# A change to a kernel

A Trainium2 kernel in raw Bass. Each change is traced through the code before it is run; then its result is given, and at the end why.

## The inputs

From the reference program:

~~~python
D_MODEL = 2048
BATCH = 1
SEQ = 256
DEPTH = 1
MIX_WIDTH = D_MODEL
DIFF_WIDTH = MIX_WIDTH // 2
SB_WIDTH = MIX_WIDTH - DIFF_WIDTH
DIFF_HEADS = 4
DIFF_QK_DIM = DIFF_WIDTH // (2 * DIFF_HEADS)
DIFF_V_DIM = 2 * DIFF_QK_DIM
SB_HEADS = 8
SB_HEAD_DIM = SB_WIDTH // SB_HEADS
D_FF = ((8 * D_MODEL // 3 + 255) // 256) * 256
ROPE_THETA = 500000.0
ROPE_DIM = DIFF_QK_DIM // 4
Q_BLOCK = 128
EPS = 1e-5
DIFF_QK_COLS = DIFF_HEADS * DIFF_QK_DIM
DIFF_V_COLS = DIFF_HEADS * DIFF_V_DIM
IN_COLS = 4 * DIFF_QK_COLS + DIFF_V_COLS + 3 * SB_WIDTH
kernel_name = "hybrid_diffattn_stickbreaking_macaron"
_drawn_inputs = setup_inputs
def setup_inputs(seed: int = 0) -> dict:
    key = jax.random.key(seed)
    ks = jax.random.split(key, 24)
    f32 = jnp.float32
    nrm = lambda k, shape, s: jax.random.normal(k, shape, f32) * s
    gain = lambda k, n: 1.0 + 0.01 * jax.random.normal(k, (DEPTH, n), f32)
    return {
        "x": jax.random.normal(ks[0], (BATCH, SEQ, D_MODEL), f32),
        "ffn1_norm": gain(ks[1], D_MODEL),
        "ffn1_w_gate": nrm(ks[2], (DEPTH, D_MODEL, D_FF), D_MODEL ** -0.5),
        "ffn1_w_up": nrm(ks[3], (DEPTH, D_MODEL, D_FF), D_MODEL ** -0.5),
        "ffn1_w_down": nrm(ks[4], (DEPTH, D_FF, D_MODEL), D_FF ** -0.5),
        "mix_norm": gain(ks[5], D_MODEL),
        "w_in": nrm(ks[6], (DEPTH, D_MODEL, IN_COLS), D_MODEL ** -0.5),
        "q_norm": gain(ks[7], DIFF_QK_DIM),
        "k_norm": gain(ks[8], DIFF_QK_DIM),
        "lambda_q1": nrm(ks[9], (DEPTH, DIFF_QK_DIM), 0.1),
        "lambda_k1": nrm(ks[10], (DEPTH, DIFF_QK_DIM), 0.1),
        "lambda_q2": nrm(ks[11], (DEPTH, DIFF_QK_DIM), 0.1),
        "lambda_k2": nrm(ks[12], (DEPTH, DIFF_QK_DIM), 0.1),
        "subln": gain(ks[13], DIFF_V_DIM),
        "w_out": nrm(ks[14], (DEPTH, MIX_WIDTH, D_MODEL), MIX_WIDTH ** -0.5),
        "ffn2_norm": gain(ks[15], D_MODEL),
        "ffn2_w_gate": nrm(ks[16], (DEPTH, D_MODEL, D_FF), D_MODEL ** -0.5),
        "ffn2_w_up": nrm(ks[17], (DEPTH, D_MODEL, D_FF), D_MODEL ** -0.5),
        "ffn2_w_down": nrm(ks[18], (DEPTH, D_FF, D_MODEL), D_FF ** -0.5),
        "final_norm": gain(ks[19], D_MODEL),
    }
def setup_inputs(seed=0):
    import zlib
    import numpy as np
    out = dict(_drawn_inputs(seed))
    spreads = {}
    factors = {'ffn1_norm': 8.0,
     'mix_norm': 5.838,
     'q_norm': 23.653,
     'k_norm': 23.969,
     'lambda_q1': 3.513,
     'subln': 64.0,
     'ffn2_norm': 44.51,
     'final_norm': 33.894,
     'lambda_q2': 6.841,
     'lambda_k2': 3.734}
    for name, (base, spread) in spreads.items():
        noise = np.random.default_rng([zlib.crc32(name.encode()), seed]).standard_normal(out[name].shape)
        drawn = base * np.exp(spread * noise) if base else spread * noise
        out[name] = __import__('jax').numpy.asarray(drawn.astype(out[name].dtype))
    for name, factor in factors.items():
        out[name] = (out[name] * factor).astype(out[name].dtype)
    return out
~~~

## The kernel

This version passes the check below. Parts that the changes do not touch are left out, as marked.

~~~python
from contextlib import ExitStack
import concourse.bass as bass
from concourse import mybir
F32 = mybir.dt.float32
F32R = mybir.dt.float32r
ALU = mybir.AluOpType
ACT = mybir.ActivationFunctionType
AX_X = mybir.AxisListType.X
P = 128
STRIP = 256
EPS = 1e-5
LAMBDA_INIT = 0.2
# ... lines 13 to 21 left out
def columns(table):
    at, out = 0, {}
    for name, n in table.items():
        out[name] = (at, at + n)
        at += n
    return out, at
def hybrid_layer(nc, x_t, params, consts, ffn1_gate, ffn1_up, ffn1_down, w_in, w_out,
# ... lines 29 to 31 left out
    T = x_t.shape[2]
    KB = D // P
    NS = D // STRIP
# ... lines 35 to 40 left out
    at = 0
    for n in (8, 8, FF // STRIP - 16):
        ff_parts.append((at, n))
        at += n
    def plan_ffn(gate, up, down, norm_in, norm_out):
        nonlocal s, g, r, part_at, moved_at
        for part, (f0, n) in enumerate(ff_parts):
            phases.append({"kind": "ffn_in", "s0": s, "g0": g, "bodies": n // 2, "kn": HALF_K, "f0": f0 // 2,
# ... lines 49 to 55 left out
            if last and norm_out == NORM_FINAL:
                phases.append({"kind": "residual", "bodies": NS // 2, "kn": n, **common})
                s, r = s + NS, r + NS
            else:
                common["last_moved"] = moved_at
                turns = last or (part == 1 and norm_out == NORM_FINAL)
                phases.append({"kind": "wide", "kn": HALF_K, "chunks": n // 2, "first": part == 0, "turns": turns,
# ... lines 63 to 67 left out
    phases.append({"kind": "mix", "s0": s, "bodies": 12, "kn": HALF_K})
    s += 24
    phases.append({"kind": "wide", "kn": HALF_K, "chunks": 4, "first": True, "turns": True, "moved": moved_at,
# ... lines 71 to 73 left out
    for n, ph in enumerate(phases):
        ph["after"] = phases[n - 1] if n else None
        ph["next_kn"] = phases[n + 1]["kn"] if n + 1 < len(phases) else None
    mix_s0 = next(ph["s0"] for ph in phases if ph["kind"] == "mix")
# ... lines 78 to 80 left out
    for p in range(2):
        for t in range(4):
            mix_strips.append(("diff_qk", 4 * p + t, (t * QK) // STRIP + p))
        for h in range(2):
            mix_strips.append(("diff_v", 2 * p + h, (4 * QK) // STRIP + 2 * p + h))
# ... lines 86 to 88 left out
    for kind, p in (("q", 0), ("k", 0), ("v", 0), ("q", 1), ("k", 1), ("v", 1),
                    ("q", 2), ("k", 2), ("q", 3), ("k", 3), ("v", 2), ("v", 3)):
        mix_strips.append(sb(kind, p))
    pe_steps = [(3, "norm", NORM_MIX), (4, "norm_spread", NORM_MIX)]
# ... lines 93 to 107 stand in the diff
    qk_bank = lambda n: 5 if n % 2 == 0 else 4
    banks_of = lambda step: str(qk_bank(step[1])) if step[0] == "qk_turn" else bank_sets[step[0]]
    order = [("norm", 0), ("rope", 0), ("x_turn", 0)] + [e[1:] for e in pe_steps]
    order += [("x_turn", 1), ("norm", NORM_FFN2), ("norm", NORM_FINAL), ("norm_spread", NORM_FINAL)]
    before = {}
    for n, step in enumerate(order):
        before[step] = {next(e for e in reversed(order[:n]) if b in banks_of(e))
                        for b in banks_of(step) if any(b in banks_of(e) for e in order[:n])}
    with ExitStack() as ctx:
        def sbuf(name, shape, dt=F32):
            return ctx.enter_context(nc.sbuf_tensor(name, [P, *shape], dt))
        def sem(name):
            return ctx.enter_context(nc.semaphore(name))
# ... lines 121 to 141 left out
        rest_gain = sbuf("rest_gain", [2])
        eps_mean = sbuf("eps_mean", [2, 2])
        subln_gain = sbuf("subln_gain", [2])
# ... lines 145 to 149 left out
        qk = sbuf("qk", [4, 2, T])
# ... lines 151 to 155 left out
        normed = sbuf("normed", [2, 2, T])
        silu_out = normed[:, :, :, :].rearrange("p t a n -> p t (a n)")
        h_blocks = h_split[:, :, :, :, :].rearrange("p (i s) k h t -> p i (s k) h t", s=2)
# ... lines 159 to 165 stand in the diff
        sum_weights = sbuf("sum_weights", [2, P], F32R)
        soft_split = sbuf("soft_split", [2, 2, 384], F32R)
        head_sq = sbuf("head_sq", [2, 4])
# ... lines 169 to 182 left out
        delta = [qk[:, 2 * i:2 * i + 2, :, :].rearrange("p h b n -> p h (b n)") for i in range(2)] + \
                [v[:, :, :, :].rearrange("p b h n -> p b (h n)"), flat(prob[:, 0:3, :], 0)]
        first_squares = [qk[:, st, :, :] for st in range(4)] + [head_out[:, h, :, :] for h in range(2)] + \
                        [squares[:, h, :, :] for h in range(2)]
        psum = ctx.enter_context(nc.psum_tensor("psum", [P, 8, 512], F32))
# ... lines 188 to 250 left out
        qk_normed = sem("qk_normed")
        qk_turned = sem("qk_turned")
        qk_ready = sem("qk_ready")
# ... lines 254 to 259 left out
        turned = sem("turned")
        turn_copied = sem("turn_copied")
        values_done = sem("values_done")
        out_squared = sem("out_squared")
# ... lines 264 to 269 stand in the diff
        diff_ready = sem("diff_ready")
        sb_scores_done = sem("sb_scores_done")
        sb_abs = sem("sb_abs")
        sb_z = sem("sb_z")
# ... lines 274 to 296 left out
        bank_freed = {
            "lambda": lambda n: (lam_exped, 1), "norm": lambda n: (norm_mean, n + 1),
            "norm_spread": lambda n: (norm_ready, 1), "rope": lambda n: (rope_ready, 1), "x_turn": lambda n: (res_done, 4 * n + 4), "qk_turn": lambda n: (qk_ready, n + 1),
            "scores": lambda n: (scored, n + 1),
            "turn": lambda n: (turn_copied, n + 1), "values": lambda n: (out_normed, n + 1),
# ... lines 302 to 337 left out
        def _(sp):
            moves = {}
            for ph in phases:
                source = weights_of(ph)
                def group_chunk(i, j):
                    c = 2 * ph["s0"] + 8 * i + j
                    sp.wait_ge(lo_made, 2 * c + 2 + 2 * (isinstance(c, int) and c == 6))
                    dst = w_raw[:, j % 4, :].rearrange("p (k n) -> p k n", n=2 * STRIP)
                    side_by_side = ph is phases[0] and isinstance(i, int) and i == 0
                    sp.dma_start(dst, source(i, j // 2 + 4 * (j % 2) if side_by_side else j)).then_inc(landed[j % 4], 16)
                def move_turned(count, quarters=4):
                    sp.wait_ge(hidden_32, count)
                    for q in range(quarters):
# ... lines 351 to 361 stand in the diff
                        group_chunk(i, j)
                        at_first = isinstance(i, int) and i == 0
                        if j == 5 and not at_first:
                            move_turned(ph["moved"] + i)
# ... lines 366 to 368 left out
                def wide_chunks(i):
                    for q in range(ph["chunks"]):
                        c = 2 * ph["s0"] + ph["chunks"] * i + q
                        sp.wait_ge(lo_made, 2 * c + 2)
                        dst = w_raw[:, c % 4, :].rearrange("p (k n) -> p k n", n=2 * STRIP)
                        sp.dma_start(dst, source(i, q)).then_inc(landed[c % 4], 16)
                        for count in moves.pop(c, ()):
                            move_turned(count, 3 if ph["g0"] is not None and ph["all_moved"] and count == ph["last_moved"] else 4)
                    if ph["turns"] and (i < 3 or ph["norm"] is None):
                        moves.setdefault(2 * ph["s0"] + ph["chunks"] * (i + 1) + 4, []).append(ph["moved"] + i + 1)
                def four_chunks(i):
                    for j in range(4):
                        c = 2 * ph["s0"] + 4 * i + j
                        sp.wait_ge(lo_made, 2 * c + 2)
                        if ph["kind"] == "mix" and 2 * i < WIDE:
                            dst = w_raw[:, j, :].rearrange("p (k s n) -> p k s n", s=2, n=STRIP)
                            for h, done in enumerate((wide_landed[j], landed[j])):
                                sp.dma_start(dst[:, :, h, :], source(i, j)(h)).then_inc(done, 16)
                            for count in moves.pop(c, ()):
                                move_turned(count)
# ... lines 389 to 394 stand in the diff
                    for i in range(ph["bodies"]):
                        four_chunks(i)
                elif ph is phases[0]:
                    for k in range(4):
                        sp.dma_start(x_res[:, k // 2, k % 2, :], x_t[:, k, :]).then_inc((x_landed if k % 2 else x_block_landed)[k // 2], 16)
                        for w in range(2):
                            dst = w_raw[:, w, :].rearrange("p (k n) -> p k n", n=2 * STRIP)
                            sp.dma_start(dst[:, k:k + 1, :], source(0, 4 * w)[:, k:k + 1, :]).then_inc(
                                landed[w] if k == 3 else piece_landed[2 * k + w], 16)
                    for j in range(2, 8, 2):
                        for st in range(j, j + 2):
                            sp.dma_start(x_res[:, st, :, :], x_t[:, 2 * st:2 * st + 2, :]).then_inc(x_landed[st], 16)
                        if j == 2:
                            dst = w_raw[:, 2, :].rearrange("p (k n) -> p k n", n=2 * STRIP)
                            for h, done in enumerate((half_landed, landed[2])):
                                sp.dma_start(dst[:, 2 * h:2 * h + 2, :], source(0, 1)[:, 2 * h:2 * h + 2, :]).then_inc(done, 16)
# ... lines 411 to 413 left out
                        if j == 2:
                            sp.dma_start(const_sb[:, 0:FIRST_CONSTS], consts[:, 0:FIRST_CONSTS]).then_inc(norm_consts_landed, 16)
                    sp.dma_start(const_sb[:, FIRST_CONSTS:], consts[:, FIRST_CONSTS:]).then_inc(consts_landed, 16)
                    with sp.Fori(1, ph["bodies"]) as i:
                        group_chunks(i)
                elif ph["kind"] == "ffn_in":
                    loop(sp, ph["bodies"], group_chunks, first=True)
# ... lines 421 to 425 left out
                elif ph["kind"] == "residual":
                    loop(sp, ph["bodies"], four_chunks)
            for n, (lo, hi) in enumerate(OUT_PARTS):
                if n % 2 == 0:
                    sp.wait_ge(out_ready, n + 1)
                    sp.dma_start(out_t[:, lo:hi, :], x_blocks[:, lo:hi, :]).then_inc(out_written, 16)
            sp.wait_ge(out_written, 16 * (len(OUT_PARTS) + 1))
# ... lines 433 to 462 left out
        def _(act):
            act.dma_start(param_sb[:, :], params).then_inc(params_landed, 16)
            nc.scalar.activation(warm[:, 1:2], nc.const_aps.tensor(1.0, (P, 1)), ACT.Copy)
            def hi_part(c, slot, kn, h):
                half = kn * STRIP // 2
                nc.scalar.activation(w_split[:, slot % 2, 0, h * half:(h + 1) * half],
                                     w_raw[:, slot, h * half:(h + 1) * half], ACT.Copy).then_inc(hi_made, 1)
            def hi_parts(c, turn, slot, kn):
                act.wait_ge(landed[slot], 16 * (turn + 1))
# ... lines 472 to 477 left out
            def copy_lo(s, j, factor):
# ... lines 479 to 481 left out
                nc.scalar.activation(lo_sum[:, j, :, :], psum[:, bank:bank + 2, 256:512], ACT.Copy,
                                     scale=factor).then_inc(lo_copied, 1)
            def x_hi_parts(strip, n):
                for b in range(2):
                    ins = nc.scalar.activation(x_split[:, strip, b, 0, :], x_res[:, strip, b, :], ACT.Copy,
                                               scale=gain_by_strip[:, n, strip, b:b + 1])
                ins.then_inc(x_hi_made, 1)
            def square_and_hi(q, strip, j, n, out=squares):
# ... lines 490 to 494 left out
                if n == NORM_FINAL:
                    act.wait_ge(squared, squared_value(q))
                    for b in range(2):
                        ins = nc.scalar.activation(x_res[:, strip, b, :], x_res[:, strip, b, :], ACT.Copy,
                                                   scale=gain_by_strip[:, n, strip, b:b + 1])
# ... lines 500 to 505 left out
            for k in range(4):
                st, b = k // 2, k % 2
                act.wait_ge((x_landed if b else x_block_landed)[st], 16)
                nc.scalar.activation(x_split[:, st, b, 0, :], x_res[:, st, b, :], ACT.Copy,
                                     scale=gain_by_strip[:, 0, st, b:b + 1]).then_inc(x_hi_made if b else entry_x_hi, 1)
                for w in range(2):
                    act.wait_ge(landed[w] if k == 3 else piece_landed[2 * k + w], 16)
                    cols = slice(2 * STRIP * k, 2 * STRIP * (k + 1))
                    nc.scalar.activation(w_split[:, w, 0, cols], w_raw[:, w, cols], ACT.Copy).then_inc(
# ... lines 515 to 532 left out
            def turned_high(part, i):
                act.wait_ge(hidden_turned, part + 1)
                nc.scalar.activation(h_blocks[:, i, :, 0, :], psum[:, 6:8, :].rearrange("p s (k t) -> p (s k) t", k=2),
                                     ACT.Copy).then_inc(hidden_hi, 1)
# ... lines 537 to 542 left out
            def ffn_in(ph):
                def body(i):
                    s = ph["s0"] + 4 * i
                    g = ph["g0"] + i
                    turn = ph["s0"] // 2 + 2 * i
# ... lines 548 to 550 left out
                    for j in range(8):
# ... lines 552 to 561 left out
                        if j == (6 if zero else 3):
# ... lines 563 to 567 left out
                            for t in range(2):
                                ins = nc.scalar.activation(silu_out[:, t, :], psum[:, t, :], ACT.Silu, scale=rstd_tok[:, t:t + 1])
                            ins.then_inc(silu_done, 1)
                loop(act, ph["bodies"], body, first=True, last=ph["kn"] != ph["next_kn"])
            def group_norm(ph, i):
                act.wait_ge(res_done, ph["r0"] + i + 1)
                for j in range(2):
                    square_and_hi(8 * ph["norm"] + 2 * i + j, 2 * i + j, j, ph["norm"], normed if i == 3 else squares)
# ... lines 576 to 579 left out
            def group_squares(ph, i):
                n = ph["norm"]
                for j in range(2):
                    if i < 3:
                        act.wait_ge(squares_added, 8 * n + 2 * i + j + 2 * n)
                    nc.scalar.activation((normed if i == 3 else squares)[:, j, :, :], x_res[:, 2 * i + j, :, :],
                                         ACT.Square).then_inc(squared, 1)
            def move_last_quarter(count):
                act.wait_ge(hidden_32, count)
                for a in range(4):
                    act.dma_start(hidden_moved[96:128, a, :, :, :], turned_32[32 * a:32 * a + 32, 3, :, :, :]).then_inc(hidden_landed, 16)
# ... lines 591 to 607 left out
            def residual(ph):
                n = ph["norm"]
                def last_strip():
# ... lines 611 to 615 left out
                    for b in range(2):
                        ins = nc.scalar.activation(x_res[:, NS - 1, b, :], x_res[:, NS - 1, b, :], ACT.Copy,
                                                   scale=gain_by_strip[:, n, NS - 1, b:b + 1])
# ... lines 619 to 622 left out
                def body(i):
                    at_start = isinstance(i, int) and i == 0
                    at_end = isinstance(i, int) and i == ph["bodies"] - 1
                    for j in range(2):
                        s = ph["s0"] + 2 * i + j
                        turn = ph["s0"] // 2 + i + j
# ... lines 629 to 632 left out
                        if kn is not None:
                            hi_parts(2 * s + 2, turn, a, kn)
# ... lines 635 to 640 left out
                        if kn is not None:
                            hi_parts(2 * s + 3, turn, b, kn)
# ... lines 643 to 649 left out
            def sb_hi_parts(p):
                act.wait_ge(sb_values_done, p + 1)
                nc.scalar.activation(h_split[:, 4 + p, :, 0, :], psum[:, 4:6, 0:256], ACT.Copy).then_inc(sb_hi, 1)
            def mix(ph):
                after = {cc: [] for cc in range(48)}
                def qk_square(n):
                    j = qk_strip[n] % 2
                    act.wait_ge(psum_freed, freed_value(ph["s0"] + (qk_strip[n] | 1)))
# ... lines 658 to 663 left out
                def evict_first(m):
# ... lines 665 to 668 left out
                    if mix_strips[m][0] == "diff_qk":
                        n = qk_strip.index(m)
                        if n:
                            act.wait_ge(qk_normed, n - 1)
                        ins = nc.scalar.activation(strip_sum[:, 0, :, :], psum[:, bank:bank + 2, 0:STRIP], ACT.Copy)
                    else:
                        act.wait_ge(norm_power, NORM_MIX + 1)
                        if m > 4:
                            act.wait_ge(values_done, 1)
# ... lines 678 to 685 stand in the diff
                def exps(p, maps):
                    if (p, maps[0]) == (0, 0):
                        act.wait_ge(lam_ones, 1)
                        nc.scalar.activation(lam_exp[:, :], psum[:, 4, 0:2], ACT.Exp).then_inc(lam_exped, 1)
                    act.wait_ge(max_step, 3 * p + 3)
                    for c in maps:
                        for b, (lo, hi) in enumerate(((0, 128), (128, 384))):
# ... lines 693 to 699 left out
                def scale_first_map(p):
                    act.wait_ge(exped, 2 * p + 2)
                    act.wait_ge(weight_step, 3 * p + 1)
                    for h in range(2):
                        for b, (lo, hi) in enumerate(((0, 128), (128, 384))):
                            ins = nc.scalar.activation(prob[:, h, lo:hi], prob[:, h, lo:hi], ACT.Copy,
                                                       scale=inv_sum[:, h, b:b + 1])
                    ins.then_inc(first_map_scaled, 1)
                def turn_copy(p):
                    act.wait_ge(turned, p + 1)
                    nc.scalar.activation(prob_t[:, :, :], psum[:, 4:6, 0:384], ACT.Copy).then_inc(turn_copied, 1)
# ... lines 711 to 716 left out
                    ins.then_inc(out_squared, 1)
                def out_hi_parts(p):
                    act.wait_ge(out_landed, 256 * (p + 1))
# ... lines 720 to 726 stand in the diff
                    act.wait_ge(sb_scores_done, p + 1)
                    act.wait_ge(out_squared, 2)
                    got = psum[:, 4:6, 0:384]
                    nc.scalar.activation(softplus, got, ACT.Abs, scale=SCALE).then_inc(sb_abs, 1)
                    nc.scalar.activation(z, got, ACT.Copy, scale=SCALE).then_inc(sb_z, 1)
                    act.wait_ge(sb_abs, p + 1)
                    nc.scalar.activation(softplus, softplus, ACT.Exp, scale=-1.0).then_inc(sb_log, 1)
                    act.wait_ge(sb_log, 2 * p + 1)
                    nc.scalar.activation(softplus, softplus, ACT.Ln, bias=1.0).then_inc(sb_log, 1)
                def sb_soft_high(p):
                    act.wait_ge(sb_soft, 2 * p + 2)
                    nc.scalar.activation(soft_split[:, 0, :, :], softplus, ACT.Copy).then_inc(sb_soft_hi, 1)
# ... lines 739 to 741 left out
                for cc, kind, n in pe_steps:
                    if kind == "scores":
                        after[cc + 2].append((exps_1, n))
                        after[cc + 3].append((exps_2, n))
                        after[cc + 4].append((scale_first_map, n))
                    if kind == "turn":
                        after[cc].append((turn_copy, n))
                    if kind == "qk_turn":
                        after[cc].append((qk_gain, n))
                    if kind == "values":
                        after[cc].append((out_square, n))
                    if kind == "sb_scores":
                        after[cc].append((sb_logs, n))
                        after[cc + 1].append((sb_soft_high, n))
                    if kind == "sb_sums":
# ... lines 757 to 762 stand in the diff
                    s = ph["s0"] + m
                    for half in range(2):
                        cc = 2 * m + half
# ... lines 766 to 768 left out
                        elif half:
                            if kind == "sb_qk":
                                copy_lo(s, m % 2, 1.0)
                            else:
# ... lines 773 to 775 left out
                                for b in range(2):
                                    ins = nc.scalar.activation(lo_sum[:, m % 2, b, :], psum[:, 2 * (m % 2) + b, 256:512],
                                                               ACT.Copy, scale=rstd_tok[:, b:b + 1])
# ... lines 779 to 787 left out
                        if cc % 4 == 3 and kind == "diff_qk":
                            qk_square(qk_strip.index(m - 1))
                            qk_square(qk_strip.index(m))
                        for task, p in after[cc]:
                            task(p)
            for ph in phases:
                {"ffn_in": ffn_in, "wide": wide, "residual": residual, "mix": mix}[ph["kind"]](ph)
            for n, (lo, hi) in enumerate(OUT_PARTS):
                if n == 0:
                    act.wait_ge(norm_spread_done, 3)
                    nc.scalar.activation(rstd[:, :], psum[:, 7, 0:T], ACT.Copy).then_inc(norm_ready, 1)
# ... lines 799 to 805 left out
        def _(dve):
            dve.sem_inc(lo_made, LO_CREDIT)
            dve.sem_inc(psum_freed, FREED_CREDIT)
            stt = nc.vector.scalar_tensor_tensor
# ... lines 810 to 823 left out
            def x_lo_parts(q, strip, n):
                dve.wait_ge(x_hi_made, q + 1)
                for b in range(2):
                    ins = stt(x_split[:, strip, b, 1, :], x_res[:, strip, b, :], gain_by_strip[:, n, strip, b:b + 1],
# ... lines 828 to 868 left out
            for k in range(4):
                st, b = k // 2, k % 2
                dve.wait_ge(x_hi_made if b else entry_x_hi, st + 1)
                stt(x_split[:, st, b, 1, :], x_res[:, st, b, :], gain_by_strip[:, 0, st, b:b + 1],
# ... lines 873 to 887 left out
            def prepare():
                dve.wait_ge(consts_landed, 16)
                for n, name in enumerate(("q_norm", "k_norm")):
# ... lines 891 to 894 left out
                    nc.vector.tensor_copy(rest_gain[:, n:n + 1], param(name)).then_inc(prepared, 1)
                dve.wait_ge(prepared, 2)
                nc.vector.memset(rest_gain[0:32, :], 1.0).then_inc(prepared, 1)
# ... lines 898 to 914 left out
            def moved_low(i, g):
                dve.wait_ge(hidden_hi, g + 1)
                for t in range(2):
                    high, low = (h_blocks[:, i, :, n, t * P:(t + 1) * P].rearrange("p b (a j) -> p b a j", a=4) for n in range(2))
# ... lines 919 to 975 left out
            def group_sums(ph, i):
                for j in range(2):
                    add_squares(8 * ph["norm"] + 2 * i + j, (normed if i == 3 else squares)[:, j, :, :], ph["norm"])
# ... lines 979 to 984 left out
            def x_from_moved(ph, i):
                dve.wait_ge(hidden_landed, 256 * (ph["moved"] + i + 1))
                for t in range(2):
                    blocks = x_blocks[:, 4 * i:4 * i + 4, t * P:(t + 1) * P].rearrange("p b (a j) -> p b a j", a=4)
                    ins = nc.vector.tensor_tensor(blocks, hidden_moved[:, :, :, t, :].rearrange("p a b j -> p b a j"), blocks, ALU.add)
                ins.then_inc(res_done, 1)
            def wide(ph):
                for i in range(4):
# ... lines 993 to 995 left out
                    for q in range(ph["chunks"]):
                        c = 2 * ph["s0"] + ph["chunks"] * i + q + 2
                        if q == ph["chunks"] - 1:
                            dve.wait_ge(chunk_used, used_value(c - 2))
                            for t in range(2):
# ... lines 1001 to 1005 left out
                                else:
                                    ins = stt(sums[:, t, :], got, ph["factor"], sums[:, t, :], ALU.mult, ALU.add)
# ... lines 1008 to 1018 left out
                        if q == ph["chunks"] - 1 and by_move:
                            if ph["g0"] is not None:
                                dve.wait_ge(psum_freed, ph["s0"] + FREED_CREDIT + sum(freed_steps(ph)[:i + 1]))
                            for t in range(2):
                                from_ = (psum[:, bank + t, :] if ph["g0"] is None else sums[:, t, :])
                                ins = nc.vector.transpose(turned_32[:, :, :, t, :].rearrange("p q b j -> p b q j"),
# ... lines 1025 to 1028 left out
                                dve.wait_ge(psum_freed, ph["s0"] + FREED_CREDIT + sum(freed_steps(ph)[:i + 1]))
# ... lines 1030 to 1036 left out
            def residual(ph):
                n = ph["norm"]
                def body(i):
                    at_start = isinstance(i, int) and i == 0
                    at_end = isinstance(i, int) and i == ph["bodies"] - 1
                    for j in range(2):
# ... lines 1043 to 1052 left out
                        if n == NORM_FINAL and at_end and j:
                            for block, done in enumerate(((last_block, 1), (chunk_used, used_value(2 * s + 1)))):
                                dve.wait_ge(*done)
                                stt(x_res[:, strip, block, :], psum[:, 2 * j + block, 0:256], ph["factor"], x_res[:, strip, block, :],
# ... lines 1057 to 1059 left out
                        stt(x_res[:, strip, :, :], psum[:, 2 * j:2 * j + 2, 0:256], ph["factor"], x_res[:, strip, :, :],
# ... lines 1061 to 1073 left out
            def mix(ph):
                after = {cc: [] for cc in range(50)}
                def by_head(j):
                    return strip_sum[:, j, :, :].rearrange("p b (h d) -> p b h d", h=2)
                def qk_rope(n):
                    j = qk_strip[n] % 2
                    u = by_head(j)
                    kind = (n % 4) // 2
                    table = lambda c, d0, d1: rope_tok[:, kind, c, :, d0:d1].unsqueeze(2).broadcast_to([P, 2, 2, d1 - d0])
                    dve.wait_ge(psum_freed, freed_value(ph["s0"] + (qk_strip[n] | 1)))
# ... lines 1084 to 1087 left out
                def qk_means(n):
                    dve.wait_ge(qk_squared, n + 1)
                    stt(head_mean[:, n % 2, :].rearrange("p (b h) -> p b h", b=2),
                        head_sq[:, n % 2, :].rearrange("p (b h) -> p b h", b=2), 1.0 / P, eps_mean[:, :, :],
                        ALU.mult, ALU.add).then_inc(qk_mean_done, 1)
                    j = qk_strip[n] % 2
                    dve.wait_ge(qk_products, n + 1)
                    nc.vector.tensor_tensor(by_head(j)[:, :, :, 0:32], turned_cos[:, n % 2, :, :, :], turned_sin[:, n % 2, :, :, :],
                                            ALU.add).then_inc(qk_roped, 1)
                def qk_normalize(n):
# ... lines 1098 to 1108 stand in the diff
                    stt(prob[:, :, :], psum[:, 4:8, 0:384], SCALE, mask, ALU.mult, ALU.add).then_inc(scored, 1)
                def maxima(p):
                    dve.wait_ge(scored, p + 1)
                    nc.vector.tensor_reduce(seg_max[:, :, :], prob[:, :, :].rearrange("p c (g n) -> p c g n", n=P), AX_X,
# ... lines 1113 to 1127 left out
                def weights(p):
                    dve.wait_ge(weight_step, 3 * p + 2)
                    dve.wait_ge(first_map_scaled, p + 1)
                    for h in range(2):
                        for b, (lo, hi) in enumerate(((0, 128), (128, 384))):
                            ins = stt(prob[:, h, lo:hi], prob[:, 2 + h, lo:hi], inv_sum[:, 2 + h, b:b + 1],
# ... lines 1134 to 1139 left out
                def out_normalize(p):
# ... lines 1141 to 1145 left out
                    for t in range(2):
                        ins = nc.vector.transpose(turned_32[:, :, :, t, :].rearrange("p q b j -> p b q j"),
                                                  out_tok[:, 512 * t:512 * (t + 1)].rearrange("p (b q j) -> p b q j", b=4, q=4))
                    ins.then_inc(out_32, 1)
                def out_lo_parts(p):
                    dve.wait_ge(out_hi, p + 1)
                    for h in range(2):
# ... lines 1153 to 1159 stand in the diff
                    return ap.rearrange("p h (g n) -> p h g n", n=P)[:, :, 0:3:2, :]
                def on_diagonals(name):
                    return const(name).unsqueeze(1).unsqueeze(1).broadcast_to([P, 2, 2, P])
                def sb_softplus(p):
                    dve.wait_ge(sb_log, 2 * p + 2)
                    stt(softplus, z, 0.0, softplus, ALU.max, ALU.add).then_inc(sb_soft, 1)
# ... lines 1166 to 1172 left out
                def sb_exponent(p):
                    dve.wait_ge(sb_sums_done, p + 1)
                    nc.vector.tensor_tensor(sb_weight, z, psum[:, 6:8, 0:384], ALU.subtract).then_inc(sb_expo, 1)
                    dve.wait_ge(sb_expo, 2 * p + 1)
# ... lines 1177 to 1190 stand in the diff
                    if kind == "sb_scores":
                        after[cc].append((sb_softplus, n))
                        after[cc + 1].append((sb_soft_low, n))
                    if kind == "sb_sums":
                        after[cc].append((sb_exponent, n))
                    if kind == "sb_values" and cc < 48:
                        after[cc].append((sb_lo_parts, n))
                for cc, kind, n in pe_steps:
                    if kind == "scores":
                        after[cc].append((masked, n))
                        after[cc + 1].append((maxima, n))
                        after[cc + 3].append((inverses, n))
                        after[cc + 4].append((weights, n))
                for cc, p in out_read_at.items():
                    after[cc].append((out_lo_parts, p))
                def mix_scale(n, j):
                    nc.vector.tensor_tensor(qk[:, n % 2, :, :], strip_sum[:, j, :, :], both(rstd[:, :]),
                                            ALU.mult).then_inc(mix_scaled, 1)
                def evict_second(m):
# ... lines 1210 to 1223 left out
                for m, (kind, n, _) in enumerate(mix_strips):
                    s = ph["s0"] + m
                    j = m % 2
                    for half in range(2):
# ... lines 1228 to 1231 left out
                        elif half:
# ... lines 1233 to 1235 left out
                            else:
                                dve.wait_ge(lo_copied, copied_value(s))
                                for b in range(2):
                                    out = v[:, b, n % 2, :] if kind == "diff_v" else v[:, b, 0, :]
                                    ins = stt(out, psum[:, 2 * j + b, 0:256], rstd_tok[:, b:b + 1],
# ... lines 1241 to 1245 left out
                        for task, p in early[cc]:
# ... lines 1247 to 1262 left out
            for ph in phases:
                {"ffn_in": ffn_in, "wide": wide, "residual": residual, "mix": mix}[ph["kind"]](ph)
# ... lines 1265 to 1275 left out
        def _(pe):
# ... lines 1277 to 1298 left out
            def chunk(c, slot, j, kn, second, left, block_ready=None, still=False, turning=None):
                pe.wait_ge(lo_made, lo_value(c))
                w = w_split[:, slot % 2, :, 0:kn * STRIP].rearrange("p l (k n) -> p l k n", n=STRIP)
                for k in range(kn):
# ... lines 1303 to 1309 left out
                    def high(b):
# ... lines 1311 to 1313 left out
                    def low(b):
# ... lines 1315 to 1317 left out
                    if last:
                        low(0)
                        low(1)
                        high(0)
                        ins = high(1)
                    else:
                        high(0)
                        high(1)
# ... lines 1326 to 1355 left out
            def turn_rope():
                pe.wait_ge(prepared, 3)
                wait_banks("rope", 0)
                for n in range(2):
                    for c in range(2):
                        for b in range(2):
                            at = 128 * n + 64 * c + 32 * b
# ... lines 1363 to 1365 left out
            def hidden_turn(g):
                pe.wait_ge(psum_freed, g[1])
                pe.wait_ge(hidden_ready, g[0])
                for k in range(4):
                    for b in range(2):
                        at = (k % 2) * T + b * P
                        ins = nc.tensor.transpose(psum[:, 6 + k // 2, at:at + P], hidden_tok[:, b, k * P:(k + 1) * P], const("ident"))
                ins.then_inc(hidden_turned, 1)
            def x_turn(n):
# ... lines 1375 to 1377 left out
                for k in range(4):
                    for b in range(2):
                        at = (k % 2) * T + b * P
# ... lines 1381 to 1497 left out
            def qk_turn(n):
                pe.wait_ge(qk_normed, n + 1)
                wait_banks("qk_turn", n)
# ... lines 1501 to 1507 stand in the diff
                pe.wait_ge(qk_ready, 4 * p + 4)
                wait_banks("scores", p)
                for c in range(4):
                    q, k = qk[:, c // 2, c % 2, :], qk[:, 2 + c // 2, c % 2, :]
# ... lines 1512 to 1514 left out
            def turn(p):
                pe.wait_ge(weight_step, 3 * p + 3)
                wait_banks("turn", p)
# ... lines 1518 to 1525 left out
            def values(p):
# ... lines 1527 to 1529 left out
                wait_banks("values", p)
# ... lines 1531 to 1535 left out
            def sb_scores(p):
                pe.wait_ge(mix_scaled, 2 * p + 2)
                wait_banks("sb_scores", p)
                for h in range(2):
                    q, k = qk[:, 0, h, :], qk[:, 1, h, :]
# ... lines 1541 to 1553 left out
            def sb_values(p):
                pe.wait_ge(sb_weights, p + 1)
                m = next(m for m, e in enumerate(mix_strips) if e[:2] == ("sb_v", 4 + p))
# ... lines 1557 to 1566 left out
            steps = {"lambda": lambda_sums, "norm": norm, "norm_spread": norm_spread, "qk_turn": qk_turn,
                     "scores": scores, "turn": turn, "values": values, "sb_scores": sb_scores, "sb_sums": sb_sums, "sb_values": sb_values}
            def mix(ph):
                for m, (kind, _, _) in enumerate(mix_strips):
                    s = ph["s0"] + m
                    for half in range(2):
# ... lines 1573 to 1583 left out
                        for cc, step, n in pe_steps:
                            if cc == 2 * m + half:
                                steps[step](n)
            for ph in phases:
                {"ffn_in": ffn_in, "wide": wide, "residual": residual, "mix": mix}[ph["kind"]](ph)
# ... lines 1589 to 1606 left out
    after = key[None, :] > key[:, None]
# ... lines 1608 to 1639 left out
~~~

## The check

Each version is built for the chip and then run in the instruction-level simulator with its race detector on. The run must end, and the outputs must be finite and agree with the reference within bounds. A version can fail by a data race, a semaphore race, a deadlock, NaN or inf, wrong values, a read of memory that it has not written, or a refusal by the build. The simulator fills memory that was never written with NaN and refuses most reads of bytes that still belong to an earlier tile.

## Change 1, to the kernel above

~~~diff
--- before.py
+++ after.py
@@ -93,15 +93,19 @@
     qk_strip = (0, 1, 2, 3, 6, 7, 8, 9)
     WIDE = 12
     for n, m in enumerate(qk_strip):
-        pe_steps.append((2 * (m | 1) + 3, "qk_turn", n))
-    pe_steps.append((11, "lambda", 0))
+        if n >= 4:
+            pe_steps.append((2 * (m | 1) + 3, "qk_turn", n))
+    pe_steps.append((13, "lambda", 0))
     for p in range(2):
-        pe_steps += [(12 * p + 10, "scores", p), (12 * p + 15, "turn", p), (12 * p + 16, "values", p)]
+        late = 2 * (p == 0)
+        pe_steps += [(12 * p + 10 + late, "scores", p), (12 * p + 15 + late + late // 2, "turn", p), (12 * p + 16 + late + late // 2, "values", p)]
     for p, (a, b, c) in enumerate(((29, 31, 33), (34, 36, 38), (40, 42, 46), (44, 46, 48))):
         pe_steps += [(a, "sb_scores", p), (b, "sb_sums", p), (c, "sb_values", p)]
     rank = {"values": 0, "sb_values": 0, "qk_turn": 0}
-    out_moves = {23: 0, 35: 1}
-    out_read_at = {22: 0, 37: 1}
+    qk_moves = {9: 0, 13: 1}
+    qk_read_at = {7: 0, 11: 1}
+    out_moves = {26: 0, 35: 1}
+    out_read_at = {26: 0, 37: 1}
     pe_steps.sort(key=lambda e: (e[0], rank.get(e[1], 1)))
     bank_sets = {"lambda": "4", "rope": "4", "x_turn": "67", "norm": "45", "norm_spread": "6", "scores": "4567", "turn": "45", "values": "67",
                  "sb_scores": "45", "sb_sums": "67", "sb_values": "45"}
@@ -159,7 +163,7 @@
         turned_32 = head_out[:, :, :, :].rearrange("p a b n -> p (a b n)").rearrange("p (q b t j) -> p q b t j", q=4, b=4, t=2)
         hidden_moved = lo_sum[:, :, :, :].rearrange("p a b n -> p (a b n)").rearrange("p (a b t j) -> p a b t j", a=4, b=4, t=2)
         out_tok = qk[:, 2:4, :, :].rearrange("p a b n -> p (a b n)")
-        out_moved = [hidden_moved, normed[:, :, :, :].rearrange("p a b n -> p (a b n)").rearrange("p (a b t j) -> p a b t j", a=4, b=4, t=2)]
+        out_moved = normed[:, :, :, :].rearrange("p a b n -> p (a b n)").rearrange("p (a b t j) -> p a b t j", a=4, b=4, t=2)
         hidden_tok = strip_sum[:, :, :, :].rearrange("p t a n -> p t (a n)")
         turned_cos = sbuf("turned_cos", [2, 2, 2, 32])
         turned_sin = sbuf("turned_sin", [2, 2, 2, 32])
@@ -264,6 +268,8 @@
         out_mean = sem("out_mean")
         out_power_done = sem("out_power_done")
         out_normed = sem("out_normed")
+        qk_32 = sem("qk_32")
+        qk_landed = sem("qk_landed")
         out_32 = sem("out_32")
         out_landed = sem("out_landed")
         out_hi = sem("out_hi")
@@ -351,11 +357,17 @@
                         for a in range(4):
                             sp.dma_start(hidden_moved[32 * q:32 * q + 32, a, :, :, :], turned_32[32 * a:32 * a + 32, q, :, :, :]).then_inc(
                                 hidden_landed, 16)
+                def move_qk(pair):
+                    sp.wait_ge(qk_32, pair + 1)
+                    for q in range(4):
+                        for a in range(4):
+                            sp.dma_start(hidden_moved[32 * q:32 * q + 32, a, :, :, :], turned_32[32 * a:32 * a + 32, q, :, :, :]).then_inc(
+                                qk_landed, 16)
                 def move_out(p):
                     sp.wait_ge(out_32, p + 1)
                     for q in range(4):
                         for a in range(4):
-                            sp.dma_start(out_moved[p][32 * q:32 * q + 32, a, :, :, :], turned_32[32 * a:32 * a + 32, q, :, :, :]).then_inc(
+                            sp.dma_start(out_moved[32 * q:32 * q + 32, a, :, :, :], turned_32[32 * a:32 * a + 32, q, :, :, :]).then_inc(
                                 out_landed, 16)
                 def group_chunks(i):
                     for j in range(8):
@@ -389,6 +401,8 @@
                         else:
                             dst = w_raw[:, j, 0:ph["kn"] * STRIP].rearrange("p (k n) -> p k n", n=STRIP)
                             sp.dma_start(dst, source(i, j)).then_inc(landed[j], 16)
+                        if ph["kind"] == "mix" and c - 2 * ph["s0"] in qk_moves:
+                            move_qk(qk_moves[c - 2 * ph["s0"]])
                         if ph["kind"] == "mix" and c - 2 * ph["s0"] in out_moves:
                             move_out(out_moves[c - 2 * ph["s0"]])
                 if ph["kind"] == "mix":
@@ -678,8 +692,17 @@
                         for b in range(2):
                             ins = nc.scalar.activation(v[:, b, 0, :], psum[:, bank + b, 0:STRIP], ACT.Copy, scale=rstd_tok[:, b:b + 1])
                     ins.then_inc(lo_copied, 2)
+                def moved_qk_gain(pair):
+                    act.wait_ge(qk_landed, 256 * (pair + 1))
+                    for n in (2 * pair, 2 * pair + 1):
+                        kind = n // 2
+                        for t in range(2):
+                            ins = nc.scalar.activation(qk[:, n, :, t * P:(t + 1) * P].rearrange("p h (a j) -> p h a j", a=4),
+                                                       hidden_moved[:, :, 2 * (n % 2):2 * (n % 2) + 2, t, :].rearrange("p a h j -> p h a j"),
+                                                       ACT.Copy, scale=rest_gain[:, kind:kind + 1])
+                        ins.then_inc(qk_ready, 1)
                 def qk_gain(n):
-                    act.wait_ge(qk_turned, n + 1)
+                    act.wait_ge(qk_turned, n - 3)
                     kind = (n % 4) // 2
                     nc.scalar.activation(qk[:, n % 4, :, :], psum[:, qk_bank(n), :].rearrange("p (h t) -> p h t", h=2),
                                          ACT.Copy, scale=rest_gain[:, kind:kind + 1]).then_inc(qk_ready, 1)
@@ -720,7 +743,7 @@
                     for d in range(2):
                         for t in range(2):
                             ins = nc.scalar.activation(h_split[:, 2 * p:2 * p + 2, d, 0, t * P:(t + 1) * P].rearrange("p h (a j) -> p h a j", a=4),
-                                                       out_moved[p][:, :, d:4:2, t, :].rearrange("p a h j -> p h a j"), ACT.Copy,
+                                                       out_moved[:, :, d:4:2, t, :].rearrange("p a h j -> p h a j"), ACT.Copy,
                                                        scale=subln_gain[:, d:d + 1])
                     ins.then_inc(out_hi, 1)
                 def sb_logs(p):
@@ -757,6 +780,8 @@
                         after[cc].append((sb_exp, n))
                     if kind == "sb_values" and cc < 48:
                         after[cc].append((sb_hi_parts, n))
+                for cc, pair in qk_read_at.items():
+                    after[cc].append((moved_qk_gain, pair))
                 for cc, p in out_read_at.items():
                     after[cc].append((out_hi_parts, p))
                 for m, (kind, n, _) in enumerate(mix_strips):
@@ -1098,11 +1123,17 @@
                     j = qk_strip[n] % 2
                     dve.wait_ge(qk_power_done, n + 1)
                     dve.wait_ge(qk_roped, n + 1)
-                    if n > 1:
-                        dve.wait_ge(qk_turned, n - 1)
-                    nc.vector.tensor_tensor(normed[:, n % 2, :, :].rearrange("p b (h d) -> p b h d", h=2), by_head(j),
+                    if n > 5:
+                        dve.wait_ge(qk_turned, n - 5)
+                    nc.vector.tensor_tensor(normed[:, :, n % 2, :].rearrange("p b (h d) -> p b h d", h=2), by_head(j),
                                             head_rstd[:, n % 2, :].rearrange("p (b h) -> p b h", b=2).unsqueeze(3).broadcast_to(
                                                 [P, 2, 2, P]), ALU.mult).then_inc(qk_normed, 1)
+                    if n in (1, 3):
+                        dve.wait_ge(qk_normed, n + 1)
+                        for t in range(2):
+                            ins = nc.vector.transpose(turned_32[:, :, :, t, :].rearrange("p q b j -> p b q j"),
+                                                      silu_out[:, t, :].rearrange("p (b q j) -> p b q j", b=4, q=4))
+                        ins.then_inc(qk_32, 1)
                 def masked(p):
                     dve.wait_ge(scores_done, p + 1)
                     mask = const("causal").unsqueeze(1).broadcast_to([P, 4, 384])
@@ -1153,7 +1184,7 @@
                         for d in range(2):
                             for t in range(2):
                                 high, low = (h_split[:, 2 * p + h, d, n, t * P:(t + 1) * P].rearrange("p (a j) -> p a j", a=4) for n in range(2))
-                                ins = stt(low, out_moved[p][:, :, 2 * h + d, t, :], subln_gain[:, d:d + 1], high.bitcast(F32),
+                                ins = stt(low, out_moved[:, :, 2 * h + d, t, :], subln_gain[:, d:d + 1], high.bitcast(F32),
                                           ALU.mult, ALU.subtract)
                     ins.then_inc(diff_ready, 1)
                 def diagonals(ap):
@@ -1177,14 +1208,14 @@
                     nc.vector.tensor_tensor(diagonals(sb_weight), diagonals(sb_weight), on_diagonals("strict_neg"),
                                             ALU.add).then_inc(sb_expo, 1)
                 early = {cc: [] for cc in range(50)}
+                for n, m in enumerate(qk_strip):
+                    after[2 * (m | 1) + 1].append((qk_rope, n))
+                    early[2 * (m | 1) + 2].append((qk_means, n))
+                    after[2 * (m | 1) + 2].append((qk_normalize, n))
                 for cc, kind, n in pe_steps:
                     if kind == "norm":
                         early[cc].append((norm_means, n))
                         after[cc].append((norm_diagonal, n))
-                    if kind == "qk_turn":
-                        after[cc - 2].append((qk_rope, n))
-                        early[cc - 1].append((qk_means, n))
-                        after[cc - 1].append((qk_normalize, n))
                     if kind == "values":
                         early[cc + 1].append((out_means, n))
                         after[cc + 1].append((out_normalize, n))
@@ -1501,7 +1532,7 @@
                 for h in range(2):
                     for b in range(2):
                         at = h * T + b * P
-                        ins = nc.tensor.transpose(psum[:, qk_bank(n), at:at + P], normed[:, n % 2, b, h * P:(h + 1) * P],
+                        ins = nc.tensor.transpose(psum[:, qk_bank(n), at:at + P], normed[:, b, n % 2, h * P:(h + 1) * P],
                                                   const("ident"))
                 ins.then_inc(qk_turned, 1)
             def scores(p):
~~~

### Trace

1. The diff, hunk by hunk.
 - Schedule: `qk_turn` steps only for n >= 4 (cc 17, 17, 21, 21); lambda 11 to 13. Scores 0 goes to 12, turn 0 to 18, values 0 to 19. For p=1 they stay 22, 27, 28. New `qk_moves`, `qk_read_at`; out move 0 at chunk 26, read at cc 26.
 - `out_moved` becomes one view of `normed`.
 - Semaphores `qk_32`, `qk_landed`.
 - SP: `move_qk` copies `turned_32` (`head_out`) to `hidden_moved` (`lo_sum`), 16 DMAs; `move_out` targets `normed`.
 - ACT: `moved_qk_gain` fills `qk[:, 0..3]`; `qk_gain` waits `qk_turned` n-3; reads of `out_moved` lose their index.
 - DVE: `qk_normalize` has layout `normed[:, :, n % 2, :]`, its wait is n-5 for n > 5, and transposes follow n=1 and n=3.
 - DVE lists: rope, means and normalize are appended from `qk_strip`, ahead of the `pe_steps` loop.
 - PE: `qk_turn` reads `normed[:, b, n % 2]`.

2. Do the layouts agree? `normed` is [token half t][strip a][256]. `silu_out[:, t, :]` is 512 wide with 128-blocks b = 2*(n%2)+h. The transposes place block b, quarter q, j; the DMAs swap a and q over partitions 32q and 32a. `moved_qk_gain` reads blocks `2 * (n % 2):2 * (n % 2) + 2`, two heads. For n=3 that is blocks 2 and 3, kind 1, slot 3. PE reads [b][n%2][h*128..], the same elements. All operands are fp32 SBUF and the views match the existing out path, so values agree.

3. Counts. `move_qk(0)` gives 16*16 = 256 and `act.wait_ge(qk_landed, 256 * (pair + 1))` wants 256, then 512. Pair 1 is issued only after `qk_32` 2. Could its increments fill the first wait? `qk_32` 2 comes from `qk_normalize(3)` at cc 8, addressed in step 5. `qk_turned` counts: n=4 waits 1, n=7 waits 4; four turns happen. DVE n=6 waits 1 and n=7 waits 2, the turns of 4 and 5 that read the same slots. `qk_ready` reaches 2, 4, then 5 to 8, and `scores` wants 4p+4.

4. Deadlock? SP chunk 9 waits for `lo_made` of chunk 5 and then `qk_32` 1, made at DVE cc 4. ACT needs it at cc 7. Chunk 13 waits for chunk 9's low part and `qk_32` 2 (DVE cc 8), read at ACT cc 11. Chunk 26 waits for `out_32` 1 (DVE cc 20), read at cc 26. None points backward. Lambda at 13 precedes `exps_1` at 14, which is its first consumer; the exponent there frees bank 4.

5. Is `turned_32` overwritten for pair 1 while pair 0's DMAs read it? DVE has no `qk_landed` wait. ACT calls `qk_square(3)` at cc 7 before `moved_qk_gain(0)`, so the square gives no order. ACT's high part of a later chunk at cc 8 does come after the gain's wait, and DVE's low part of that chunk follows it. The position of that low part relative to `after[8]` is in lines 1247 to 1262, left out. If it comes first, both the turned buffer and `lo_sum` are protected. This stays unproved but plausible.

6. Is `lo_sum` otherwise idle? In the first 12 strips `evict_first` writes `strip_sum` or `v`; the printed ACT writes of `lo_sum` in the mix belong to later strips, from cc 24. The last earlier `hidden_moved` reads are on DVE before `qk_32`. This closes for the printed lines. `head_out` next serves values 0, which follows scores 0 and so `qk_landed` 512.

7. PSUM banks. Order: scores 0 (4567), lambda (4), qk_turn 4 (5), qk_turn 5 (4), turn 0 (45), values 0 (67), qk_turn 6 (5), qk_turn 7 (4), scores 1. `before` gives lambda a wait on `scored` 1, qk_turn 5 a wait on `lam_exped`, turn 0 waits on `qk_ready` 5 and 6, and qk_turns 6 and 7 a wait on `turn_copied` 1. Banks close.

8. `normed` for out 0: qk_turn 7 at cc 21 reads it last, and the DMA into it needs only `out_32` 1, which DVE signals at cc 20. SP also waits before chunk 26 for `lo_made` of chunk 22. Chunk 22's low part reuses chunk 20's slot, so it needs only PE chunk 20 finished. Is the DMA behind qk_turn 7, then? By the printed lines it is not. SP's wait passes at about DVE cc 20, while PE performs qk_turn 6 and 7 after chunk 21. `out_32` follows `qk_normed` 8 on DVE, not the turns. The DMA writes all of `normed` while TensorE may still read it.

9. Correction check on step 8: the old p=0 target was `lo_sum`, so no such reader existed; for p=1 the turns were long over. Could `out_normalize(0)` wait on the turns? Its lines 1141 to 1145 are left out, but they are unchanged and belonged to cc 17, when turns 6 and 7 lay in the future, at cc 21. A wait on them there would have stopped DVE before normalize 6. So no such wait exists for p=0. The new destination lacks an order against PE's reads.

10. The same tie at cc 20 touches another buffer. `out_tok` is `qk[:, 2:4]`, written and transposed by `out_normalize(0)` in `after[20]`. `qk_gain(6)` and `qk_gain(7)` on ACT write `qk[:, 2]` and `qk[:, 3]` at cc 21. Old order: out_normalize at 17, qk_normalize(6) at 20, so `qk_normed` 7 came after the transposes and carried the order through PE to ACT. New order: the `qk_strip` loop appends `qk_normalize` 6 and 7 to `after[20]` first, and the `pe_steps` loop appends `out_normalize` behind them. `qk_normed` 7 and 8 fire before `out_tok` is written. PE waits for those and `turn_copied`; ACT waits for `qk_turned` 3. Nothing in this chain includes `out_32`.

11. Does chunk traffic supply the order? PE chunk 21 needs low part 21, made by DVE around cc 19. ACT at cc 21 prepares chunk 23 after PE used chunk 21. Neither needs DVE past `after[20]`. The SP wait on `out_32` comes only after chunk 26's load, too late to gate cc 21. The engines run independently, as the Trainium skill's architecture page says, and only semaphores order them; so ACT's write and DVE's write and read of the same bytes are unordered.

12. Weighing. Two unordered pairs stem from moving values 0 to cc 19: ACT's `qk_gain(6)` against DVE's `out_tok`, and the out DMA into `normed` against PE's turns 6 and 7. In usual timing DVE may finish during PE's chunk 21, so values may well stay right, but a race detector judges order. Lists, counts, banks and layouts otherwise hold. Hidden waits in lines 1247 to 1262 leave some doubt. The forecast is a data race, first around cc 20 to 21.

Verdict before the run: it fails with a data race (chance of passing: 24 in 100).

### Result

The version failed with a data race.

~~~text
RaceCondition: Single-core race (core 0)
WRITE(qk) without proper synchronization with prior op WRITE(qk) which is DVE instruction #554, but this WRITE is only synchronized with DVE instructions through #552.
Prior Instruction I-4646 : DVE TensorTensor wait:S[out_power_done]>=1 out=[dt.float32@qk_set+1024:[[2048, 128], [256, 2], [512, 2], [1, 256]]] in=[dt.float32@psum_set+3072:[[4096, 128], [1, 1024]], dt.float32@out_rstd_set:[[4, 128], [1, 4], [0, 256]]] op=AluOpType.mult  update:S[out_normed]++1
Current Instruction I-2414 : ACT Activation wait:S[qk_turned]>=3 out=[dt.float32@qk_set+1024:[[2048, 128], [1, 512]]] in=[dt.float32@psum_set+2560:[[4096, 128], [1, 512]], 0, dt.float32@rest_gain_set+1:[[2, 128], [1, 1]], 0] func=ActivationFunctionType.Copy  update:S[qk_ready]++1
~~~

## Trying a fix

Step 10 found it: `out_tok` is the DVE write with `update:S[out_normed]`, and `qk_gain(6)` is the ACT write gated only by `qk_turned` 3. DVE is covered to #552, the output is #554. ACT needs `out_32` 1; step 8's DMA likewise needs `qk_turned` 4.

~~~diff
--- before.py
+++ after.py
@@ -366,4 +366,5 @@
                 def move_out(p):
                     sp.wait_ge(out_32, p + 1)
+                    sp.wait_ge(qk_turned, 4)
                     for q in range(4):
                         for a in range(4):
@@ -704,4 +705,6 @@
                 def qk_gain(n):
                     act.wait_ge(qk_turned, n - 3)
+                    if n > 5:
+                        act.wait_ge(out_32, 1)
                     kind = (n % 4) // 2
                     nc.scalar.activation(qk[:, n % 4, :, :], psum[:, qk_bank(n), :].rearrange("p (h t) -> p h t", h=2),
~~~

`out_32` 1 follows the write of `out_tok` and its transposes, so gains 6 and 7 come after both. `qk_turned` 4 ends TensorE's reads of `normed` before the DMA. Neither wait points backward: `out_normalize(0)` precedes DVE cc 21, and the turns at PE cc 21 need no chunk after 26. No count changes. The remaining risk is another hazard of the later values step in left-out lines, behind this first message. Chance of passing: 77 in 100.

The patched version passed the check.

The run bears out the two waits together; neither was tried alone, so for the need of the `qk_turned` one there is only the argument of step 8, and the patched version was not run on a chip. The patch cures the fault and keeps the whole schedule. It gives up overlap: gains 6 and 7 wait for the transposes of `out_normalize(0)`, and SP holds chunk loads after 26 until turn 7 is done.

## Why change 1 failed

The deciding rule is from the Trainium skill's architecture page: engines run independently and only semaphores order them. Before the change `out_normalize(0)` stood at cc 17, ahead of `qk_normalize(6)` at cc 20, so `qk_normed` 7 carried the order through PE to ACT; the out DMA for p=0 went to `lo_sum`, which the turns do not read. A chip is exposed too: a late `out_tok` write could overwrite the key that `scores` 1 reads.

The trace in hindsight. The forecast was right, and steps 8 and 10 were the deciding ones.

One phrase is false, in step 12: "Two unordered pairs stem from moving values 0 to cc 19". The move alone makes neither pair. The `qk` pair also needs `qk_normalize` 6 and 7 to stand ahead of `out_normalize(0)` in `after[20]`; the `normed` pair comes from making `normed` the target for p=0.

The message does not report the gap of step 8; the patched version closes it by a wait.

Step 5 rested on left-out lines about the low part's place and stayed open. The later pass, with those lines untouched, settles it for the checker. Step 4's credits and step 6's use of `head_out` also rested on left-out lines.

To carry over. When tasks in per-step lists are moved or appended by a new loop, list each engine's tasks at every shared step in append order, and check that a semaphore which used to carry an order for a reused buffer still fires after that buffer's last access, or that another wait now carries the order.
